# A change to a kernel

A Trainium2 kernel in raw Bass. Each change is traced through the code before it is run; then its result is given, and at the end why.

## The inputs

From the reference program:

~~~python
D_MODEL = 1024
BATCH = 1
SEQ = 2048
DEPTH = 2
N_MIXERS = 3
HEAD_DIM = 64
N_HEADS = D_MODEL // HEAD_DIM
MIX_WIDTH = N_HEADS * HEAD_DIM
Q_BLOCK = 128
ROPE_THETA = 10000.0
NEG_INF = -1e30
PLE_DIM = 256
MAX_POS_OFFSET = 4096
DEEPNORM_ALPHA = (2 * DEPTH) ** 0.25
DEEPNORM_BETA = (8 * DEPTH) ** -0.25
LN_EPS = 1e-5
RMS_EPS = 1e-6
SWA_WINDOW = 128
SWA_KV_HEADS = 4
SWA_GROUP = N_HEADS // SWA_KV_HEADS
SWA_KV = SWA_KV_HEADS * HEAD_DIM
SWA_IN = MIX_WIDTH + 2 * SWA_KV + MIX_WIDTH
MLA_Q_LORA = 384
MLA_KV_LORA = 256
MLA_NOPE = 64
MLA_ROPE = 32
MLA_V = 64
MLA_IN = MLA_Q_LORA + MLA_KV_LORA + MLA_ROPE + MIX_WIDTH
NSA_KV_GROUPS = 4
NSA_GROUP = N_HEADS // NSA_KV_GROUPS
NSA_KV = NSA_KV_GROUPS * HEAD_DIM
CMP_BLOCK = 32
CMP_STRIDE = 16
SEL_BLOCK = 64
N_SEL = 8
SEL_Q_BLOCK = 32
SEL_FORCE = 1e9
NSA_WINDOW = 512
PHI_HIDDEN = 256
NSA_IN = MIX_WIDTH + 6 * NSA_KV + 3 * N_HEADS + MIX_WIDTH
kernel_name = 'hybrid_swa_mla_nsa_deepnorm'
def setup_inputs(seed: int = 0) -> dict:
    key = jax.random.key(seed)
    ks = list(jax.random.split(key, 40))
    def nrm(shape, scale):
        return jax.random.normal(ks.pop(), shape, jnp.float32) * scale
    def gain(shape):
        return 1.0 + nrm(shape, 0.02)
    x = nrm((BATCH, SEQ, D_MODEL), 1.0)
    p = nrm((DEPTH, BATCH, SEQ, PLE_DIM), 1.0)
    positions = (jax.random.randint(ks.pop(), (BATCH, 1), 0, MAX_POS_OFFSET, dtype=jnp.int32)
                 + jnp.arange(SEQ, dtype=jnp.int32)[None, :]).astype(jnp.int32)
    return {
        'x': x,
        'p': p,
        'positions': positions,
        'w_out': nrm((DEPTH, MIX_WIDTH, D_MODEL), MIX_WIDTH ** -0.5 * DEEPNORM_BETA),
        'ln_g': gain((DEPTH, D_MODEL)),
        'ln_b': nrm((DEPTH, D_MODEL), 0.02),
        'pe_gate': nrm((DEPTH, D_MODEL, D_MODEL), D_MODEL ** -0.5),
        'pe_proj': nrm((DEPTH, PLE_DIM, D_MODEL), PLE_DIM ** -0.5),
        'l0_w_in': nrm((D_MODEL, SWA_IN), D_MODEL ** -0.5),
        'l0_sinks': nrm((N_HEADS,), 0.5),
        'l1_w_in': nrm((D_MODEL, MLA_IN), D_MODEL ** -0.5),
        'l1_q_norm': gain((MLA_Q_LORA,)),
        'l1_kv_norm': gain((MLA_KV_LORA,)),
        'l1_w_uq': nrm((MLA_Q_LORA, N_HEADS * (MLA_NOPE + MLA_ROPE)), MLA_Q_LORA ** -0.5),
        'l1_w_ukv': nrm((MLA_KV_LORA, N_HEADS * (MLA_NOPE + MLA_V)), MLA_KV_LORA ** -0.5),
        'l2_w_in': nrm((D_MODEL, NSA_IN), D_MODEL ** -0.5),
        'l2_cmp_pos': nrm((CMP_BLOCK, HEAD_DIM), 0.1),
        'l2_phi_k1': nrm((CMP_BLOCK * HEAD_DIM, PHI_HIDDEN), (CMP_BLOCK * HEAD_DIM) ** -0.5),
        'l2_phi_k2': nrm((PHI_HIDDEN, HEAD_DIM), PHI_HIDDEN ** -0.5),
        'l2_phi_v1': nrm((CMP_BLOCK * HEAD_DIM, PHI_HIDDEN), (CMP_BLOCK * HEAD_DIM) ** -0.5),
        'l2_phi_v2': nrm((PHI_HIDDEN, HEAD_DIM), PHI_HIDDEN ** -0.5),
        'l3_w_in': nrm((D_MODEL, SWA_IN), D_MODEL ** -0.5),
        'l3_sinks': nrm((N_HEADS,), 0.5),
    }
def setup_inputs(seed=0):
    import zlib
    import numpy as np
    out = dict(_drawn_inputs(seed))
    spreads = {}
    factors = {'l0_sinks': 8.0, 'l1_q_norm': 8.0, 'l1_kv_norm': 8.0, 'l1_w_uq': 3.231}
    for name, (base, spread) in spreads.items():
        noise = np.random.default_rng([zlib.crc32(name.encode()), seed]).standard_normal(out[name].shape)
        drawn = base * np.exp(spread * noise) if base else spread * noise
        out[name] = __import__('jax').numpy.asarray(drawn.astype(out[name].dtype))
    for name, factor in factors.items():
        out[name] = (out[name] * factor).astype(out[name].dtype)
    return out
~~~

## The kernel

This version passes the check below. Parts that the changes do not touch are left out, as marked.

~~~python
import numpy as np
import concourse.bass as bass
from concourse import mybir
from concourse.alu_op_type import AluOpType as ALU
ACT = mybir.ActivationFunctionType
AX = mybir.AxisListType
F32 = mybir.dt.float32
F32R = mybir.dt.float32r
BF16 = mybir.dt.bfloat16
I32 = mybir.dt.int32
P = 128
D_MODEL = 1024
SEQ = 2048
DEPTH = 2
HEADS = 16
HEAD_DIM = 64
KV_HEADS = 4
GROUP = HEADS // KV_HEADS
Q_LORA = 384
KV_LORA = 256
ROPE = 32
NOPE = 64
PLE = 256
ALPHA = (2 * DEPTH) ** 0.25
# ... lines 25 to 27 left out
TC = 512
NTC = SEQ // TC
# ... lines 30 to 35 left out
def wait(eng, sem, value):
    if isinstance(value, int) and value <= 0:
        return
    eng.wait_ge(sem, value)
def repeat(eng, count, body, last_apart=False):
# ... lines 41 to 44 left out
    elif end > 2:
# ... lines 46 to 49 left out
def bcast(row, n):
    return row.partition_broadcast(n)
def tile_of(parts, i, tok):
    return (parts[:, i, tok] if isinstance(i, int) else parts[:, bass.ds(i, 1), tok].rearrange(
        "p o t -> p (o t)")).bitcast(F32)
class Scope:
    def __init__(self, nc, ctx, name):
        self.nc, self.ctx, self.name, self.sems = nc, ctx, name, []
# ... lines 58 to 62 left out
    def sb(self, name, shape, dt=F32):
        return self.ctx.enter_context(self.nc.sbuf_tensor(f"{self.name}_{name}", shape, dt))
    def ps(self, name, shape, dt=F32):
        return self.ctx.enter_context(self.nc.psum_tensor(f"{self.name}_{name}", shape, dt))
    def sem(self, name):
        sem = self.nc.alloc_semaphore(f"{self.name}_{name}")
        if not name.split("_")[-1].startswith("stored"):
# ... lines 70 to 88 left out
def gemm_phase(nc, consts, name, xs, w, segments, tables=None, v=None, prep=None, stats=None, key_rope=None,
               constants=False):
    from contextlib import ExitStack
    with ExitStack() as ctx:
        s = Scope(nc, ctx, name)
        pairs = sum(n for _, n, _ in segments)
        kinds = {kind for kind, _, _ in segments}
        kcs = [xs[0][1], xs[-1][1]]
        small = kcs[0] < KD
        hi, lo, pieces = [], [], []
        for x, (src, kc, _) in enumerate(xs):
            hi.append(s.sb(f"xh{x}", [P, kc, SEQ], F32R))
            lo.append(s.sb(f"xl{x}", [P, kc, SEQ], F32R))
            width = 2 if kc % 2 == 0 else 1
            pieces += [(x, t, k, width) for t in range(NTC) for k in range(0, kc, width)]
        pieces.sort(key=lambda p: (p[1], -p[0], p[2]))
        need = [[max(n for n, p in enumerate(pieces) if p[1] == t and p[0] == x) + 1 for t in range(NTC)]
                for x in range(len(xs))]
        need = [need[0], need[-1]]
        hi, lo = [hi[0], hi[-1]], [lo[0], lo[-1]]
# ... lines 109 to 116 left out
        inner = [n for n, piece in enumerate(pieces) if prep and piece[0] == 0]
        rings = [(members, [s.sb(f"ring{r}{b}", [P, 2, TC]) for b in range(size)])
                 for r, (members, size) in enumerate(((outer, 1 if prep else 2), (inner, 2 if small else 3)))
# ... lines 120 to 137 left out
        banks = [[s.ps(f"bank{b}{t}", [P, TC]) for t in range(NTC)] for b in range(2)]
# ... lines 139 to 155 left out
                s.sem(n) for n in ("pos_in", "freq_in", "tab_steps", "tab_args", "tab_done", "tab_stored"))
        if "rope" in kinds:
            rope_out = [[s.sb(f"rope{r}{n}", [P, TC], F32R) for n in range(4)] for r in range(sets)]
        if kinds & {"raw", "silu", "resid", "gate"}:
            out_f = [s.sb(f"out_f{b}", [P, TC]) for b in range(2)]
        if kinds & {"silu", "gate"}:
            sig = s.sb("sig", [P, NTC, TC] if "gate" in kinds else [P, 1, TC])
# ... lines 163 to 169 stand in the diff
            out_h = [s.sb(f"out_h{b}", [P, SEQ], F32R) for b in range(2)]
            out_l = [s.sb(f"out_l{b}", [P, SEQ], F32R) for b in range(2)]
        if stats:
            square = s.sb("square", [P, TC])
            n_rows = len({row for g in stats["rows"].values() for row, _ in g if row is not None})
            sums = [s.sb(f"sums{r}", [P, SEQ]) for r in range(n_rows)]
            squared, added, sums_zero, row_sum, row_out, row_stored = (
                s.sem(n) for n in ("squared", "added", "sums_zero", "row_sum", "row_out", "row_stored"))
            row_items = [(r, t) for t in range(NTC) for r in range(n_rows)]
        if prep:
            cols = prep["cols"]
            n_src = len(prep["sources"])
            fold = [s.sb(f"fold{n}", [P, cols]) for n in range(n_src)]
            work = [s.sb(f"work{n}", [P, cols]) for n in range(1 if prep["kind"] == "divide" else 3)]
# ... lines 184 to 190 stand in the diff
                n_fac = 2 if prep["kind"] == "layer" else 1
                chunk_fac = [[sig[:, 2 * b + n, :] for n in range(n_fac)] for b in range(2)] if "gate" in kinds else [
                    [s.sb(f"fac{b}{n}", [P, TC]) for n in range(n_fac)] for b in range(2)]
                factor_in = [s.sem(f"factor_in{b}") for b in range(2)]
                gain = s.sb("gain", [P, kcs[0]])
                bias = s.sb("bias", [P, kcs[0]]) if prep["kind"] == "layer" else None
                gain_in, x_centred = s.sem("gain_in"), s.sem("x_centred")
            x_scaled = s.sem("x_scaled")
            own = [sum(1 for q in pieces[:n] if q[0] == 0) for n in range(len(pieces) + 1)]
# ... lines 200 to 206 stand in the diff
            v_src, v_cols, v_dst = v
            kc_v = kcs[0]
            v_parts = -(-v_cols // TC)
            v_n = v_cols // v_parts
            v_heads = v_n // HEAD_DIM
            shared = kc_v * v_cols == both
            wv_raw, wv_hi, wv_lo = (w_raw_t, w_hi_t, w_lo_t) if shared else (
# ... lines 214 to 234 left out
        starts = [sum(n for _, n, _ in segments[:g]) for g in range(len(segments))]
        def stores_of(g):
            kind, n, _ = segments[g]
            sems = seg_sems[g]
            if kind == "rope":
                return [(sems[f"stored{r}"], 64 * NTC * n // sets) for r in range(sets)]
            if kind == "split":
                return [(sems[f"stored{b}"], 32 * n) for b in range(2)]
            return [(sems[f"stored{b}"], 16 * NTC // 2 * n * (1 if kind == "gate" else 2)) for b in range(2)]
        tables_at = tables["at"] if making else next(
            (g for g, (kind, _, _) in enumerate(segments) if kind == "rope"), None)
        def staging(g):
            return segments[g][0] if segments[g][0] in ("rope", "split") else "whole"
        def each_pair(eng, body, first_tables):
            for g, (kind, n, _) in enumerate(segments):
                end = g == len(segments) - 1
                def one(li, g=g, n=n, end=end):
                    follows = not (end and isinstance(li, int) and li == n - 1)
                    if isinstance(li, int) and li == 0 and eng is not nc.sync:
# ... lines 254 to 256 left out
                    if g == tables_at and isinstance(li, int) and li == 0:
                        first_tables()
                    body(g, li, li + starts[g], follows)
                repeat(eng, n, one, last_apart=end)
        def product_of(i, b, t):
            return 2 * t + b if isinstance(i, int) and i == 0 else i * 8 + b * 4 + t
        two_pi = 2 * np.pi
        c1 = 6.28125
        c2 = float(np.floor((two_pi - c1) * 2 ** 20) / 2 ** 20)
        c3 = float(two_pi - c1 - c2)
# ... lines 267 to 273 stand in the diff
                    sp.dma_start(fold[n][:], src).then_inc(fold_in, 16)
                if prep["kind"] != "divide":
# ... lines 276 to 281 stand in the diff
                sp.dma_start(wv_raw[:], v_src).then_inc(v_in, 16)
            if key_rope:
                for tile, rows_ in ((kra, key_rope[0][0:half]), (krb, key_rope[0][half:ROPE]),
                                    (kr_cos, tables["src"][0][0:half]), (kr_sin, tables["src"][1][0:half])):
                    sp.dma_start(tile[:], kr_spread(rows_)).then_inc(kr_in, 16)
            def store_factors():
                sp.wait_ge(fold_done, 1)
                for n, (dst, src) in enumerate(zip(prep["folded"], prep["order"])):
                    sp.dma_start(dst, work[src][:]).then_inc(fold_stored, 16)
                sp.wait_ge(fold_stored, 16 * len(prep["folded"]))
            def factors(n, x, t, k, width):
# ... lines 293 to 296 left out
                if prep["kind"] == "divide":
                    rows_ = prep["rows"].rearrange("(k e o) t -> e o k t", e=2, o=1)
                    if own[n] >= nf:
                        sp.wait_ge(x_scaled, own[n] - nf + 1)
                    for e in range(2):
                        sp.dma_start(factor[own[n] % nf][e * HEAD_DIM:(e + 1) * HEAD_DIM, 0:width, :],
                                     bcast(rows_[e, 0, k:k + width, t * TC:(t + 1) * TC], HEAD_DIM)
                                     ).then_inc(factor_in[own[n] % nf], 16)
                elif k == 0:
                    if t >= 2:
                        sp.wait_ge(x_scaled, own[need[0][t - 2]])
                    for q in range(n_fac):
                        sp.dma_start(chunk_fac[t % 2][q][:], bcast(prep["rows"][q, t * TC:(t + 1) * TC], P)
# ... lines 310 to 312 left out
                if n >= nx:
                    sp.wait_ge(x_in[n % nx], 16 * (n // nx))
                src = xs[x][0].rearrange("(k p) t -> p k t", p=P)
                if xs[x][2]:
                    ring_free(sp, n)
                sp.dma_start(raw_of(n),
                             src[:, k:k + width, t * TC:(t + 1) * TC]).then_inc(x_in[n % nx], 16)
            for n in range(len(pieces)):
# ... lines 321 to 326 stand in the diff
            def table_traffic():
                if not making:
                    return
                for sem, value in stores_of(tables_at - 1):
                    sp.wait_ge(sem, value)
                if stats:
                    sp.wait_ge(squared, 2 * NTC * segments[0][1])
                for t in range(NTC):
                    if t:
                        sp.wait_ge(tab_steps, TAB_STEPS * (t - 1) + 1)
                    sp.dma_start(pos_raw, bcast(tables["positions"][t * TC:(t + 1) * TC], P)
                                 ).then_inc(pos_in, 16)
                if "dst" in tables:
# ... lines 340 to 348 stand in the diff
                        sp.dma_start(w_raw[b], w[b][i + 1]).then_inc(w_in[b], 16)
                elif v and shared:
                    for b in range(2):
                        sp.wait_ge(w_lo_ok[b], pairs)
                        sp.dma_start(v_half(wv_raw, b), v_src[:, b * both // 2:(b + 1) * both // 2]
                                     ).then_inc(v_in, 16)
                for b in range(2):
                    for t in range(NTC):
# ... lines 357 to 366 stand in the diff
                                         out_f[t % 2][:]).then_inc(sems[f"stored{t % 2}"], 16)
                        elif kind == "gate" and b == 1:
                            sp.wait_ge(sems["ready"], m + 1)
                            sp.dma_start(arg["dst"].rearrange("(r p) t -> r p t", p=P)[li, :, tok],
                                         out_f[t % 2][:]).then_inc(sems[f"stored{t % 2}"], 16)
                        elif kind == "split" and t == NTC - 1:
                            sp.wait_ge(sems["ready"], n + 1)
                            for q, tile in ((0, out_h[b]), (1, out_l[b])):
                                sp.dma_start(arg["dst"][q][li * 2 + b], tile[:].bitcast(F32)
                                             ).then_inc(sems[f"stored{b}"], 16)
                        elif kind == "rope" and b == 1:
                            sp.wait_ge(sems["ready"], m + 1)
                            for h in range(2):
                                for q in range(2):
                                    sp.dma_start(arg["dst"][q][h, li, :, tok],
# ... lines 382 to 406 left out
            for g in range(len(segments)):
# ... lines 408 to 413 left out
        def _(act):
            def split_w(b, i):
                act.wait_ge(w_in[b], (i + 1) * 16)
                wait(act, product, product_of(0, b, NTC - 1) + 1 if isinstance(i, int) and i == 1
                     else i * 8 - 4 + b * 4)
                act.copy(w_hi[b], w_raw[b]).then_inc(w_hi_ok[b], 1)
            if prep and prep["kind"] != "divide":
                act.wait_ge(fold_root, 1)
# ... lines 422 to 428 stand in the diff
                    act.wait_ge(x_scaled, own[n] + 1)
                else:
                    act.wait_ge(x_in[n % nx], 16 * (n // nx + 1))
                if prep and x == 0 and prep["kind"] == "layer":
                    for j in range(width):
                        op = act.activation(high[:, j, :], raw[:, j, :], ACT.Identity, bias=bias[:, k + j:k + j + 1])
# ... lines 435 to 440 stand in the diff
                    act.wait_ge(product, 8 * pairs - 4 + 4 * b)
                    act.copy(v_half(wv_hi, b), v_half(wv_raw, b)).then_inc(v_w_hi, 1)
                else:
                    act.wait_ge(v_in, 16)
                    act.copy(wv_hi[:], wv_raw[:]).then_inc(v_w_hi, 1)
            if v and not shared:
                split_v(0)
            def table_sines():
                for t in range(NTC if making else 0):
                    tok = slice(t * TC, (t + 1) * TC)
                    act.wait_ge(tab_args, t + 1)
                    act.activation(sin[:, tok], td[:], ACT.Sin)
                    act.activation(cos[:, tok], ta[:], ACT.Sin).then_inc(tab_done, 1)
# ... lines 454 to 460 stand in the diff
                        if kind in ("raw", "silu", "split") or (kind == "gate" and b == 0):
                            act.wait_ge(product, product_of(i, b, t) + 1)
                        if kind == "raw":
                            wait(act, sems[f"stored{t % 2}"], (li * 4 + b * 2 + t // 2) * 16)
                            if stats and g in stats["rows"]:
                                wait(act, added, n)
                            act.copy(out_f[t % 2][:], banks[b][t][:]).then_inc(sems["ready"], 1)
                            act.wait_ge(sems["ready"], n + 1)
                            act.sem_inc(bank_free[b], 1)
                            if stats and g in stats["rows"]:
                                act.activation(square[:], out_f[t % 2][:], ACT.Square).then_inc(squared, 1)
                        elif kind == "resid":
                            act.wait_ge(sems["ready"], n + 1)
                            wait(act, added, n * 2)
                            act.activation(square[:], out_f[t % 2][:], ACT.Square).then_inc(squared, 1)
                        elif kind == "silu":
                            wait(act, sems["ready"], n)
                            act.activation(sig[:, 0, :], banks[b][t][:], ACT.Sigmoid).then_inc(sems["sig"], 1)
                        elif kind == "split":
                            if t == 0:
                                wait(act, sems[f"stored{b}"], li * 32)
                            act.copy(out_h[b][:, t * TC:(t + 1) * TC], banks[b][t][:]).then_inc(sems["hi"], 1)
                        elif kind == "gate" and b == 0:
                            wait(act, sems["prod"], 0 if isinstance(li, int) and li == 0 else m - 3)
                            act.activation(sig[:, t, :], banks[0][t][:], ACT.Sigmoid).then_inc(sems["sig"], 1)
                        elif kind == "rope" and b == 1:
                            wait(act, sems[f"stored{t % sets}"], (li * (NTC // sets) + t // sets) * 64)
                            act.wait_ge(sems["sum_a"], m + 1)
                            act.copy(rope_out[t % sets][0][:], temps[t % sets][0][:]).then_inc(sems["hi_a"], 1)
# ... lines 490 to 496 stand in the diff
            if v:
                for n, (h, blk) in enumerate(v_items):
                    act.wait_ge(v_prod, n + 1)
                    grp = n // v_group
                    if n % v_group == 0 and grp >= 2:
                        act.wait_ge(v_stored[grp % 2], 16 * (grp // 2))
                    act.copy(v_out[grp % 2][:, :, n % v_group, 0, :],
                             banks[(n // 4) % 2][n % 4][:, 0:v_n].rearrange("p (h d) -> p h d", d=HEAD_DIM)
                             ).then_inc(v_hi, 1)
            if stats:
                for n, (r, t) in enumerate(row_items):
                    act.wait_ge(row_sum, n + 1)
                    act.copy(sums[r][0:1, t * TC:(t + 1) * TC], banks[0][n % 4][0:1, :]).then_inc(row_out, 1)
        @block.vector
        def _(dve):
            vec = nc.vector
            def split_w(b, i):
                dve.wait_ge(w_hi_ok[b], i + 1)
                vec.tensor_tensor(w_lo[b], w_raw[b], w_hi[b].bitcast(F32),
                                  ALU.subtract).then_inc(w_lo_ok[b], 1)
            def fold_factors():
# ... lines 518 to 524 left out
                if prep["kind"] == "divide":
# ... lines 526 to 530 left out
                if prep["kind"] == "layer":
# ... lines 532 to 538 left out
                vec.tensor_scalar(work[1][:], work[1][:], prep["eps"], None, ALU.add).then_inc(fold_root, 1)
# ... lines 540 to 542 left out
            if prep:
                fold_factors()
            def scale(n, x, t, k, width):
                if not prep or x != 0 or prep["kind"] == "divide":
                    return
                if prep["kind"] == "layer":
# ... lines 549 to 559 left out
            def lower(n, x, t, k, width):
                dve.wait_ge(x_hi, n + 1)
                low, high = at_piece(lo, pieces[n]), at_piece(hi, pieces[n]).bitcast(F32)
                raw = ready_of(n)
                if prep and x == 0 and prep["kind"] == "layer":
                    for j in range(width):
                        op = vec.scalar_tensor_tensor(low[:, j, :], raw[:, j, :], bias[:, k + j:k + j + 1],
                                                      high[:, j, :], ALU.add, ALU.subtract)
                else:
                    op = vec.tensor_tensor(low, raw, high, ALU.subtract)
                op.then_inc(x_lo, 1)
# ... lines 571 to 581 stand in the diff
                if shared:
                    vec.tensor_tensor(v_half(wv_lo, b), v_half(wv_raw, b), v_half(wv_hi, b).bitcast(F32),
                                      ALU.subtract).then_inc(v_w_lo, 1)
                else:
                    vec.tensor_tensor(wv_lo[:], wv_raw[:], wv_hi[:].bitcast(F32),
                                      ALU.subtract).then_inc(v_w_lo, 1)
            if v and not shared:
                split_v(0)
            def table_angles():
# ... lines 591 to 601 left out
                for t in range(NTC):
# ... lines 603 to 605 left out
                    step(vec.tensor_scalar(tb[:], ang, float(1 / two_pi), None, ALU.mult))
# ... lines 607 to 616 left out
                    vec.tensor_scalar(ta[:], tb[:], -1.0, float(np.pi / 2), ALU.mult, ALU.add).then_inc(tab_args, 1)
                dve.wait_ge(tab_done, NTC)
            def rotate(sems, i, m, t):
                a, c = banks[0][t], banks[1][t]
                tok = slice(t * TC, (t + 1) * TC)
                dve.wait_ge(product, product_of(i, 1, t) + 1)
                wait(dve, sems["ready"], m - (sets - 1))
                for out, x, table in zip(temps[t % sets], (a, c, c, a), (cos, sin, cos, sin)):
                    vec.tensor_tensor(out[:], x[:], table[:, tok], ALU.mult).then_inc(sems["steps"], 1)
                dve.wait_ge(sems["steps"], m * 4 + 4)
                dve.sem_inc(bank_free[0], 1)
                dve.sem_inc(bank_free[1], 1)
            def lower_parts(sems, m, t):
                out, (first, _, second, _) = rope_out[t % sets], temps[t % sets]
                dve.wait_ge(sems["hi_a"], m + 1)
                vec.tensor_tensor(out[1][:], first[:], out[0][:].bitcast(F32), ALU.subtract)
                dve.wait_ge(sems["hi_b"], m + 1)
                vec.tensor_tensor(out[3][:], second[:], out[2][:].bitcast(F32), ALU.subtract
                                  ).then_inc(sems["ready"], 1)
# ... lines 636 to 642 stand in the diff
                        tok = slice(t * TC, (t + 1) * TC)
                        if kind == "silu":
                            dve.wait_ge(sems["sig"], n + 1)
                            wait(dve, sems[f"stored{t % 2}"], (li * 4 + b * 2 + t // 2) * 16)
                            vec.tensor_tensor(out_f[t % 2][:], banks[b][t][:], sig[:, 0, :], ALU.mult
                                              ).then_inc(sems["ready"], 1)
                            dve.wait_ge(sems["ready"], n + 1)
                            dve.sem_inc(bank_free[b], 1)
                        elif kind == "split":
                            dve.wait_ge(sems["hi"], n + 1)
                            vec.tensor_tensor(out_l[b][:, tok], banks[b][t][:], out_h[b][:, tok].bitcast(F32),
                                              ALU.subtract).then_inc(sems["ready"], 1)
                            dve.wait_ge(sems["ready"], n + 1)
# ... lines 656 to 665 stand in the diff
                        elif kind == "gate" and b == 1:
                            dve.wait_ge(sems["sig"], m + 1)
                            dve.wait_ge(product, product_of(i, 1, t) + 1)
                            wait(dve, sems["part"], m)
                            vec.tensor_tensor(prod[:], banks[1][t][:], sig[:, t, :], ALU.mult
                                              ).then_inc(sems["prod"], 1)
                            dve.wait_ge(sems["prod"], m + 1)
                            dve.sem_inc(bank_free[0], 1)
                            dve.sem_inc(bank_free[1], 1)
                            wait(dve, sems["ready"], m)
                            vec.tensor_tensor(part[:], prod[:], tile_of(lo[0], i, tok), ALU.add
                                              ).then_inc(sems["part"], 1)
                        elif kind == "rope" and b == 1:
                            rotate(sems, i, m, t)
                            if sets == 1:
                                lower_parts(sems, m, t)
                            else:
                                if t:
                                    lower_parts(sems, m - 1, t - 1)
# ... lines 685 to 691 stand in the diff
            if v:
                for n, (h, blk) in enumerate(v_items):
                    dve.wait_ge(v_hi, n + 1)
                    out = v_out[(n // v_group) % 2]
                    vec.tensor_tensor(out[:, :, n % v_group, 1, :],
                                      banks[(n // 4) % 2][n % 4][:, 0:v_n].rearrange(
                                          "p (h d) -> p h d", d=HEAD_DIM),
                                      out[:, :, n % v_group, 0, :].bitcast(F32), ALU.subtract).then_inc(v_ready, 1)
        @block.tensor
        def _(pe):
            def body(i):
                first = isinstance(i, int) and i == 0
                order = [(b, t) for t in range(NTC) for b in range(2)] if first else [
                    (b, t) for b in range(2) for t in range(NTC)]
                for b, t in order:
                    if t == 0:
                        pe.wait_ge(w_lo_ok[b], i + 1)
                    wait(pe, bank_free[b], 0 if first else i * 4 + (t - 3))
                    tok = slice(t * TC, (t + 1) * TC)
                    for k in range(kcs[b]):
                        if first and (k == 0 or ready_at(b, t, k) != ready_at(b, t, k - 1)):
                            pe.wait_ge(x_lo, ready_at(b, t, k))
                        at = slice(k * P, (k + 1) * P)
                        nc.tensor.matmul(banks[b][t][:], w_hi[b][:, at], hi[b][:, k, tok],
                                         start=(k == 0), stop=False)
                        nc.tensor.matmul(banks[b][t][:], w_hi[b][:, at], lo[b][:, k, tok],
                                         start=False, stop=False)
                        last = nc.tensor.matmul(banks[b][t][:], w_lo[b][:, at], hi[b][:, k, tok],
# ... lines 720 to 722 left out
            if v:
                pe.wait_ge(v_w_lo, 2 if shared else 1)
                for n, (h, blk) in enumerate(v_items):
# ... lines 726 to 729 left out
                    out = banks[(n // 4) % 2][n % 4][:, 0:v_n]
                    tok = slice(blk * P, (blk + 1) * P)
                    for k in range(kc_v):
                        at = slice(k * v_cols + h * v_n, k * v_cols + (h + 1) * v_n)
                        nc.tensor.matmul(out, hi[0][:, k, tok], wv_hi[:, at], start=(k == 0), stop=False)
                        nc.tensor.matmul(out, hi[0][:, k, tok], wv_lo[:, at], start=False, stop=False)
                        last = nc.tensor.matmul(out, lo[0][:, k, tok], wv_hi[:, at],
                                                start=False, stop=(k == kc_v - 1))
                    last.then_inc(v_prod, 1)
            if stats:
                pe.wait_ge(bank_free[0], 4 * pairs)
                for n, (r, t) in enumerate(row_items):
                    if stats["last_adds"]:
                        pe.wait_ge(added, stats["adds"] - 2 * (NTC - 1 - t))
                    elif n == 0:
# ... lines 745 to 747 left out
                    nc.tensor.matmul(banks[0][n % 4][0:1, :], consts["ones"][:, 0:1],
                                     sums[r][:, t * TC:(t + 1) * TC], start=True, stop=True).then_inc(row_sum, 1)
        @block.gpsimd
        def _(pool):
# ... lines 752 to 758 left out
            if prep and prep["kind"] in ("divide", "layer"):
                for n, (x, t, k, width) in enumerate(pieces):
# ... lines 761 to 765 left out
                    if prep["kind"] == "divide":
                        m = own[n]
                        pool.wait_ge(factor_in[m % nf], 32 * (m // nf + 1))
                        pool.tensor_tensor(scaled, raw, factor[m % nf][:, 0:width, :], ALU.mult).then_inc(x_scaled, 1)
# ... lines 770 to 788 left out
            def body(g, li, i, follows):
                kind, _, arg = segments[g]
                sems = seg_sems[g]
                for b in range(2):
                    for t in range(NTC):
                        n = li * 8 + b * 4 + t
                        m = li * 4 + t
                        tok = slice(t * TC, (t + 1) * TC)
                        if kind == "resid":
                            (row_s, _), (row_q, _) = stats["rows"][g]
                            wait(pool, added, n * 2)
                            pool.wait_ge(sems["ready"], n + 1)
                            pool.tensor_tensor(sums[row_s][:, tok], sums[row_s][:, tok], out_f[t % 2][:], ALU.add
                                               ).then_inc(added, 1)
                            pool.wait_ge(squared, n + 1)
                            pool.tensor_tensor(sums[row_q][:, tok], sums[row_q][:, tok], square[:], ALU.add
                                               ).then_inc(added, 1)
                        elif kind == "raw":
                            row = stats["rows"][g][li * 2 + b][0]
                            pool.wait_ge(squared, n + 1)
                            if row is None:
                                pool.sem_inc(added, 1)
                            else:
                                pool.tensor_tensor(sums[row][:, tok], sums[row][:, tok], square[:], ALU.add
                                                   ).then_inc(added, 1)
                                pool.wait_ge(added, n + 1)
                        elif kind == "gate" and b == 1:
                            pool.wait_ge(sems["part"], m + 1)
                            wait(pool, sems[f"stored{t % 2}"], (li * 2 + t // 2) * 16)
                            pool.tensor_tensor(out_f[t % 2][:], part[:], tile_of(hi[0], i, tok), ALU.add
                                               ).then_inc(sems["ready"], 1)
                        elif kind == "rope" and b == 1:
# ... lines 821 to 826 left out
            if stats and "raw" in kinds:
                for li in range(segments[0][1]):
                    body(0, li, li, True)
            elif kinds & {"resid", "gate", "rope"}:
                for g, (kind, n, _) in enumerate(segments):
                    if kind in ("resid", "gate", "rope"):
                        repeat(pool, n, lambda li, g=g: body(g, li, li + starts[g], True))
def attention_phase(nc, consts, name, cfg):
    from contextlib import ExitStack
    with ExitStack() as ctx:
# ... lines 837 to 854 left out
        zeros = s.sb("zeros", [P, TC if any(st["first"] and st["last"] for st in steps[0]) else P])
# ... lines 856 to 891 left out
        def alone(st):
            return st["first"] and st["last"]
        def operations(st):
            return (0 if st["first"] and not alone(st) else 1) + (1 if st["second"] and st["off"] else 0)
        for unit_steps in steps:
            for k, st in enumerate(unit_steps):
                st["second"] = k > 0 and unit_steps[k - 1]["first"] and not st["first"]
# ... lines 899 to 902 left out
        def sums_using(it, b, k):
            return sums(it, b, k + 1 if steps[b][k]["first"] and not alone(steps[b][k]) else k)
# ... lines 905 to 915 left out
        def is_first(it, b):
            return isinstance(it, int) and it == 0 and b == 0
# ... lines 918 to 940 left out
        def is_end(it):
            return isinstance(it, int) and it == its
        tail = lag + 3
        @block.sync
        def _(sp):
            def load_high(it, b):
                if not (isinstance(it, int) and it == 0):
# ... lines 948 to 950 left out
            def load_low(it, b):
                u = unit(it, b)
                if sinks is not None and b == 0:
                    if not is_first(it, b):
                        sp.wait_ge(sink_e_ok, u)
                    sp.dma_start(sink_q[:], sinks[it * GROUP:(it + 1) * GROUP].partition_broadcast(P)
                                 if isinstance(it, int) else
# ... lines 958 to 962 left out
                for n, (dst, src) in enumerate(cfg["load_b"](it, b, q_lo[b], k_lo[b], vals[b])):
                    if n == cfg["n_load_b"] - 1 and not (isinstance(it, int) and it == 0):
# ... lines 965 to 980 left out
            def store(it, b, c):
# ... lines 982 to 985 left out
                sp.dma_start(cfg["den_dst"](it, b, c), cfg["row"](den_row[c % 2])
# ... lines 987 to 990 left out
            def body(it):
                for b in range(2):
                    follows = b == 0 or not (isinstance(it, int) and it == its - 1)
                    nxt, prev = next_of(it, b), prev_of(it, b)
                    if follows:
# ... lines 996 to 999 left out
                    if follows:
# ... lines 1001 to 1004 left out
                    for c in range(1, chunks - 1):
                        load_gate(it, b, c)
                        store(it, b, c - 1)
                        if follows and c == cfg["max_after_chunk"]:
# ... lines 1009 to 1019 left out
        def _(pe):
# ... lines 1021 to 1045 left out
            def weigh(it, b, k):
# ... lines 1047 to 1050 left out
                if st["first"] and not (is_first(it, b) and c < 2):
# ... lines 1052 to 1056 left out
                mm(out, v, p_hi[buf(b, k)][:, off:TC], st["first"], False)
# ... lines 1058 to 1076 left out
            def body(it):
                for b in range(2):
                    follows = b == 0 or not (isinstance(it, int) and it == its - 1)
# ... lines 1080 to 1082 left out
                    for k, st in enumerate(steps[b]):
# ... lines 1084 to 1088 left out
                        out = cfg["split"](bank[:, off:TC])
# ... lines 1090 to 1100 left out
                        if follows:
# ... lines 1102 to 1110 left out
        def _(act):
# ... lines 1112 to 1138 left out
            def body(it):
                for b in range(2):
                    follows = b == 0 or not (isinstance(it, int) and it == its - 1)
                    for k, st in enumerate(steps[b]):
# ... lines 1143 to 1155 left out
                        if follows and k == last_at[b] + 3:
# ... lines 1157 to 1162 left out
        def _(dve):
# ... lines 1164 to 1216 left out
            def body(it):
                for b in range(2):
                    follows = b == 0 or not (isinstance(it, int) and it == its - 1)
                    nxt = next_of(it, b)
                    for k, st in enumerate(steps[b]):
                        n = step0(it, b) + k
                        off = st["off"]
                        if follows:
# ... lines 1225 to 1231 left out
                        if follows:
# ... lines 1233 to 1241 left out
        def _(pool):
# ... lines 1243 to 1257 left out
            def body(it):
                for b in range(2):
                    for k, st in enumerate(steps[b]):
# ... lines 1261 to 1268 left out
                        elif st["second"]:
# ... lines 1270 to 1274 left out
                        elif not st["first"]:
# ... lines 1276 to 1282 left out
def swa_config(q, k, v, gates, out, dens, sinks, sink_exps):
    half_b = NB // 2
    steps, items = [], []
    for b in range(2):
        st, it = [], []
        for c in range(half_b):
            own = c + b
            blks = ([(own - 1, "prev_t")] if own > 0 else []) + [(own, "causal_t")]
            for n, (kb, mask) in enumerate(blks):
                st.append(dict(chunk=c, k=kb, v=kb, off=0, mask=mask, first=n == 0, last=n == len(blks) - 1))
# ... lines 1293 to 1298 left out
    def tok(b):
# ... lines 1300 to 1305 left out
    def keys(it, b, tile, part):
        t0, n = tok(b)
# ... lines 1308 to 1313 left out
    def load_b(it, b, q_lo, k_lo, vals):
        yield from queries(it, b, q_lo, 1)
        yield from keys(it, b, k_lo, 1)
        t0, n = tok(b)
# ... lines 1318 to 1321 left out
    return dict(rows=HEAD_DIM, q_cols=SEQ * GROUP // 2, k_cols=(half_b + 1) * P, v_blocks=half_b + 1,
# ... lines 1323 to 1328 left out
                split=lambda bank: bank.rearrange("p (j t) -> p j t", j=GROUP),
                max_row=lambda row: row.rearrange("o (n t) -> o n t", t=P),
                row=lambda tile: tile[:].rearrange("o (j t) -> o j t", j=GROUP),
# ... lines 1332 to 1336 left out
def mla_config(q_nope, q_rope, k_nope, k_rope, v, gates, out, dens):
    steps, items, gather = [], [], []
    for c in range(NTC):
        for kb in range(4 * c + 4):
            off = max(0, kb - 4 * c) * P
            steps.append(dict(chunk=c, k=kb, v=kb, off=off, mask="causal_t" if kb >= 4 * c else None,
                              first=kb == 0, last=kb == 4 * c + 3))
# ... lines 1344 to 1366 left out
    return dict(rows=NOPE + ROPE, q_cols=SEQ, k_cols=SEQ, v_blocks=NB, scale=MLA_SCALE, iterations=HEADS // 2,
                chunks=NTC, steps=[steps, steps], items=[items, items], sinks=None, max_cols=len(items),
# ... lines 1369 to 1372 left out
                q_view=lambda tile, c, off: tile[:, c * TC + off:(c + 1) * TC], split=lambda bank: bank,
                max_row=lambda row: row.rearrange("o (n t) -> o n t", t=P), row=lambda tile: tile[:],
                den_dst=lambda it, b, c: dens.rearrange("(h o) t -> h o t", o=1)[
                    it * 2 + b, :, c * TC:(c + 1) * TC],
                max_after_chunk=NTC - 2)
def build(nc, a, out):
    from contextlib import ExitStack
    ctx = ExitStack()
    with ctx:
# ... lines 1382 to 1394 left out
        def close_layer(layer, x, attn, sources, dst):
            summed, sums = dram(f"sum{layer}", [D_MODEL, SEQ]), dram(f"sums{layer}", [2, SEQ])
            inv = dram(f"inv{layer}", [HEADS, SEQ])
            gemm_phase(nc, consts, f"wo{layer}", [(attn, KD, False)], [a[f"w_out{layer}_{b}"] for b in range(2)],
                       [("resid", KD // 2, dict(old=x, dst=summed))],
                       prep=dict(kind="divide", cols=HEADS * SEQ // P, sources=[spread(d) for d in sources],
                                 folded=[spread(inv)], order=[0], rows=inv),
                       stats=dict(rows={0: [(0, False), (1, True)]}, adds=2 * KD * NTC, last_adds=True, dst=sums))
            factors = dram(f"factors{layer}", [2, SEQ])
            gemm_phase(nc, consts, f"pe{layer}", [(summed, KD, False), (a[f"p{layer}"], PLE // P, True)],
                       [a[f"pe_gate{layer}"], a[f"pe_proj{layer}"]], [("gate", KD, dict(dst=dst))],
                       prep=dict(kind="layer", cols=SEQ // P, sources=[spread(sums[n:n + 1]) for n in range(2)],
# ... lines 1407 to 1427 left out
        gemm_phase(nc, consts, "in1", [(x1, KD, False)], [a["w_in1_0"], a["w_in1_1"]],
                   [("raw", len(latent) // 2, dict(dst=c1)), ("silu", 4, dict(dst=z1))],
                   tables=dict(positions=a["positions"], freq=a["freq1"], at=1, dst=mla_tables),
                   stats=dict(rows={0: latent}, adds=len(latent) * NTC, last_adds=False,
# ... lines 1432 to 1434 left out
        gemm_phase(nc, consts, "uq", [(c1[0:Q_LORA], nq, False)], [a["w_uq_0"], a["w_uq_1"]],
                   [("split", 1, dict(dst=[d[0:2] for d in qn])), ("rope", 2, dict(dst=qr)),
                    ("split", 3, dict(dst=[d[2:] for d in qn]))], tables=dict(src=mla_tables),
                   prep=rms("rms_q", sums1[0:1], a["q_norm"]), key_rope=(c1[Q_LORA:Q_LORA + ROPE], kr))
        kn, v1 = parts("kn", [HEADS // 2, P, SEQ]), dram("v1", [HEADS, P, NB, P])
        gemm_phase(nc, consts, "ukv", [(c1[Q_LORA + P:], nkv, False)], [a["w_uk_0"], a["w_uk_1"]],
                   [("split", 4, dict(dst=kn))], v=(a["w_uv"], HEADS * HEAD_DIM, v1),
                   prep=rms("rms_kv", sums1[1:2], a["kv_norm"]))
# ... lines 1443 to 1448 left out
def lay_out(x, p, positions, w_out, ln_g, ln_b, pe_gate, pe_proj, l0_w_in, l0_sinks, l1_w_in, l1_q_norm,
# ... lines 1450 to 1464 left out
    def rotary(first, heads, dim, stride=None):
        stride, half = stride or dim, dim // 2
        per = P // half
        return np.concatenate([first + (g + np.arange(per))[:, None] * stride + s * half + np.arange(half)
# ... lines 1469 to 1504 left out
~~~

## The check

Each version is built for the chip and then run in the instruction-level simulator with its race detector on. The run must end, and the outputs must be finite and agree with the reference within bounds. A version can fail by a data race, a semaphore race, a deadlock, NaN or inf, wrong values, a read of memory that it has not written, or a refusal by the build. The simulator fills memory that was never written with NaN and refuses most reads of bytes that still belong to an earlier tile.

## Change 1, to the kernel above

~~~diff
--- before.py
+++ after.py
@@ -163,7 +163,7 @@
         if making:
             pos, ang, pos_raw = out_f[0][:], sig[:, 0, :], out_f[1][:].bitcast(I32)
         if "resid" in kinds:
-            old = s.sb("old", [P, TC])
+            old = [s.sb(f"old{b}", [P, TC]) for b in range(2)]
         if "gate" in kinds:
             prod, part = rings[0][1][0][:, 0, :], rings[0][1][0][:, 1, :]
         if "split" in kinds:
@@ -184,7 +184,7 @@
             fold_in, fold_steps, fold_root, fold_done, fold_stored = (
                 s.sem(n) for n in ("fold_in", "fold_steps", "fold_root", "fold_done", "fold_stored"))
             if prep["kind"] == "divide":
-                nf = 3
+                nf = 2
                 factor = [s.sb(f"factor{b}", [P, 2, TC]) for b in range(nf)]
                 factor_in = [s.sem(f"factor_in{b}") for b in range(nf)]
             else:
@@ -200,7 +200,7 @@
         seg_sems = [{n: s.sem(f"seg{g}_{n}") for n in {
             "rope": ("steps", "sum_a", "sum_b", "hi_a", "hi_b", "ready") + ("stored0", "stored1")[:sets],
             "raw": ("ready", "stored0", "stored1"), "silu": ("sig", "ready", "stored0", "stored1"),
-            "split": ("hi", "ready", "stored0", "stored1"), "resid": ("old", "ready", "stored0", "stored1"),
+            "split": ("hi", "ready", "stored0", "stored1"), "resid": ("old0", "old1", "ready", "stored0", "stored1"),
             "gate": ("sig", "prod", "part", "ready", "stored0", "stored1")}[kind]}
             for g, (kind, _, _) in enumerate(segments)]
         if v:
@@ -267,7 +267,7 @@
         magic = 1.5 * 2 ** 23
         @block.sync
         def _(sp):
-            for b in range(2):
+            def load_first(b):
                 sp.dma_start(w_raw[b], w[b][0]).then_inc(w_in[b], 16)
             if prep:
                 for n, src in enumerate(prep["sources"]):
@@ -276,6 +276,9 @@
                     sp.dma_start(gain[:], prep["gain"]).then_inc(gain_in, 16)
                     if bias is not None:
                         sp.dma_start(bias[:], prep["bias"]).then_inc(gain_in, 16)
+            load_first(0)
+            if prep:
+                load_first(1)
             if making:
                 sp.dma_start(freq[:], tables["freq"]).then_inc(freq_in, 16)
             if v and not shared:
@@ -321,6 +324,8 @@
                 load_pieces(n)
                 if prep:
                     factors(n, *pieces[n])
+                elif n == 0:
+                    load_first(1)
             if tables and not making:
                 for tile, src in ((cos, tables["src"][0]), (sin, tables["src"][1])):
                     sp.dma_start(tile[:], src).then_inc(tab_in, 16)
@@ -340,9 +345,15 @@
                     sp.wait_ge(tab_done, NTC)
                     for tile, dst in ((cos, tables["dst"][0]), (sin, tables["dst"][1])):
                         sp.dma_start(dst, tile[:]).then_inc(tab_stored, 16)
+            def load_old(g, n, row, t):
+                wait(sp, seg_sems[g]["ready"], n - 1)
+                sp.dma_start(old[t % 2][:], segments[g][2]["old"].rearrange("(r p) t -> r p t", p=P)[
+                    row, :, t * TC:(t + 1) * TC]).then_inc(seg_sems[g][f"old{t % 2}"], 16)
             def body(g, li, i, follows):
                 kind, _, arg = segments[g]
                 sems = seg_sems[g]
+                if kind == "resid" and isinstance(li, int) and li == 0:
+                    load_old(g, 0, 0, 0)
                 if follows:
                     for b in range(2):
                         sp.wait_ge(w_lo_ok[b], i + 1)
@@ -357,10 +368,9 @@
                         n = li * 8 + b * 4 + t
                         m = li * 4 + t
                         tok = slice(t * TC, (t + 1) * TC)
-                        if kind == "resid":
-                            wait(sp, sems["ready"], n)
-                            sp.dma_start(old[:], arg["old"].rearrange("(r p) t -> r p t", p=P)[i * 2 + b, :, tok]
-                                         ).then_inc(sems["old"], 16)
+                        n_place, n_last = b * 4 + t, segments[g][1] * 8 - 1
+                        if kind == "resid" and (follows or n != n_last):
+                            load_old(g, n + 1, i * 2 + (n_place + 1) // NTC, (t + 1) % NTC)
                         if kind in ("raw", "silu", "resid"):
                             sp.wait_ge(sems["ready"], n + 1)
                             sp.dma_start(arg["dst"].rearrange("(r p) t -> r p t", p=P)[li * 2 + b, :, tok],
@@ -422,7 +432,8 @@
                 act.activation(work[1][:], work[1][:], ACT.Sqrt).then_inc(fold_steps, 1)
                 act.wait_ge(gain_in, 16 if bias is None else 32)
             split_w(0, 0)
-            split_w(1, 0)
+            if prep:
+                split_w(1, 0)
             for n, (x, t, k, width) in enumerate(pieces):
                 raw, high = ready_of(n), at_piece(hi, pieces[n])
                 if prep and x == 0:
@@ -435,6 +446,8 @@
                 else:
                     op = act.copy(high, raw)
                 op.then_inc(x_hi, 1)
+                if not prep and n == 0:
+                    split_w(1, 0)
             def split_v(b):
                 if shared:
                     act.wait_ge(v_in, 32)
@@ -454,7 +467,10 @@
             def body(g, li, i, follows):
                 kind, _, arg = segments[g]
                 sems = seg_sems[g]
+                first = isinstance(i, int) and i == 0
                 for b in range(2):
+                    if first and follows:
+                        split_w(b, 1)
                     for t in range(NTC):
                         n = li * 8 + b * 4 + t
                         m = li * 4 + t
@@ -490,7 +506,8 @@
                             act.wait_ge(sems["sum_b"], m + 1)
                             act.copy(rope_out[t % sets][2][:], temps[t % sets][2][:]).then_inc(sems["hi_b"], 1)
                     if follows:
-                        split_w(b, i + 1)
+                        if not first:
+                            split_w(b, i + 1)
                     elif v and shared:
                         split_v(b)
             each_pair(act, body, table_sines)
@@ -571,11 +588,14 @@
             if prep and prep["kind"] != "divide":
                 dve.wait_ge(gain_in, 16 if bias is None else 32)
             split_w(0, 0)
-            split_w(1, 0)
+            if prep:
+                split_w(1, 0)
             for n in range(len(pieces)):
                 scale(n, *pieces[n])
                 if n:
                     lower(n - 1, *pieces[n - 1])
+                if not prep and n == 1:
+                    split_w(1, 0)
             lower(len(pieces) - 1, *pieces[-1])
             def split_v(b):
                 dve.wait_ge(v_w_hi, b + 1)
@@ -636,7 +656,10 @@
             def body(g, li, i, follows):
                 kind, _, arg = segments[g]
                 sems = seg_sems[g]
+                first = isinstance(i, int) and i == 0
                 for b in range(2):
+                    if first and follows:
+                        split_w(b, 1)
                     for t in range(NTC):
                         n = li * 8 + b * 4 + t
                         m = li * 4 + t
@@ -656,10 +679,10 @@
                             dve.sem_inc(bank_free[b], 1)
                         elif kind == "resid":
                             dve.wait_ge(product, product_of(i, b, t) + 1)
-                            dve.wait_ge(sems["old"], (n + 1) * 16)
+                            dve.wait_ge(sems[f"old{t % 2}"], (li * 4 + b * 2 + t // 2 + 1) * 16)
                             wait(dve, sems[f"stored{t % 2}"], (li * 4 + b * 2 + t // 2) * 16)
                             wait(dve, added, n * 2)
-                            vec.scalar_tensor_tensor(out_f[t % 2][:], old[:], float(ALPHA), banks[b][t][:],
+                            vec.scalar_tensor_tensor(out_f[t % 2][:], old[t % 2][:], float(ALPHA), banks[b][t][:],
                                                      ALU.mult, ALU.add).then_inc(sems["ready"], 1)
                             dve.wait_ge(sems["ready"], n + 1)
                             dve.sem_inc(bank_free[b], 1)
@@ -685,7 +708,8 @@
                                 if t == NTC - 1:
                                     lower_parts(sems, m, t)
                     if follows:
-                        split_w(b, i + 1)
+                        if not first:
+                            split_w(b, i + 1)
                     elif v and shared:
                         split_v(b)
             each_pair(dve, body, table_angles)
~~~

### Trace

1. Hunks in order.
 - `old` becomes `old[0..1]`, each [P, TC].
 - `nf` goes from 3 to 2, so there are two `factor` tiles and two `factor_in` semaphores.
 - The resid semaphore `old` becomes `old0` and `old1`.
 - On sync, the initial `w_raw` loads become `load_first(b)`, placed after the prep loads. Without prep, b=1 follows piece 0.
 - `load_old` loads one tile ahead. The body's resid load becomes a load for n+1.
 - Scalar and vector: without prep, `split_w(1, 0)` moves inside the piece loop.
 - Scalar and vector bodies: for pair 0, `split_w(b, 1)` goes before the t loop of b instead of after it.
 - The DVE resid step waits on `old{t%2}` and reads `old[t % 2]`.

2. Space. A [P, TC] fp32 tile is 2 KiB per partition and a [P, 2, TC] factor is 4 KiB. The wo phase gains 2 and loses 4. Its semaphores gain one (`old1`) and lose one (`factor_in2`). Other phases allocate as before.

3. Factor ring with nf = 2. Sync waits `x_scaled >= own[n] - nf + 1` when `own[n] >= nf`.
 - At m = 0 and 1 there is no wait.
 - At m = 2 the wait is 1, so piece 0, the last reader of slot 0, is finished.
 - At m = 7 the wait is 6, so piece 5 is finished with slot 1.
 
 The pool waits `factor_in[m % nf] >= 32 * (m // nf + 1)`: 32 for m = 0 and 1, 64 for m = 2, 128 for m = 7. Two DMAs of 16 fill each use. The Trainium skill warns that two DMAs in flight on one semaphore may fill a count early. Here the wait demands the full 32 of the pair, and the next pair on that slot is issued only after the pool has multiplied, so no later increment can help meet the earlier wait.

 Could the shorter ring deadlock? `factors(n)` waits only for piece n-2, whose raw data and factor were issued earlier on sync. Some pool waits are in left-out lines, but they do not depend on `nf` in anything printed.

4. Initial weights with prep. Sync issues fold sources, gain and bias, then w_raw[0] and w_raw[1], before the pieces. The scalar fold waits `fold_root` and `gain_in`, both fed without the weights, and then `split_w(0,0)` and `split_w(1,0)` wait `w_in[b] >= 16`. `store_factors` waits `fold_done`, which vector produces ahead of its splits. No cycle forms.

5. Initial weights without prep. Sync order is w_raw[0], piece 0, w_raw[1], piece 1 and onward.
 - Scalar: `split_w(0,0)`, piece 0, `split_w(1,0)`. The product value is 0*8-4+4 = 0, which `wait` skips, while `w_in[1] >= 16` is met by the load already issued.
 - Vector: `split_w(0,0)`, then at n=1 `lower(0)` and `split_w(1,0)`, waiting `w_hi_ok[1] >= 1`.
 
 Would one piece only leave b=1 never split on vector? `pieces` covers NTC = 4 chunks, so n = 1 exists. PE needs `w_lo_ok[1] >= 1` at its second group and waits for it explicitly.

6. Early `split_w(b, 1)`, b = 0. Scalar waits `w_in[0] >= 32` and product >= product_of(0,0,3)+1 = 7. PE order in pair 0 is (0,0),(1,0),…,(0,3),(1,3), so the seventh product is (0,3), the last reader of w_hi[0] and w_lo[0]. Matmuls complete in program order according to the Trainium skill, hence 7 means all of b=0 is finished.

 Question: can PE reach 7 while scalar evacuates nothing? In pair 0 the bank wait is `0 if first`, which `wait` skips. There are eight banks and all `x_lo` increments precede the vector body. PE runs through all eight without evacuation, so the wait is met.

 `w_in[0] >= 32` needs sync's body 0, which waits only `w_lo_ok[b] >= 1` before `sp.dma_start(w_raw[b], w[b][i + 1])`. In a resid phase the new `load_old(g, 0, 0, 0)` ahead of it waits for -1, which is skipped.

7. Early `split_w(1, 1)`. Scalar reaches it after its b=0 tiles and waits product >= 8. Vector reaches it after its own b=0 tiles and waits `w_hi_ok[1] >= 2`. By kind:
 - silu: scalar b=0 waits `ready`, which vector b=0 makes before its b=1 split.
 - raw: scalar waits `added`, from the pool, and `stored`, from sync; vector's b=0 loop does nothing.
 - split: vector b=0 follows `hi`; neither needs b=1 work.
 - gate and rope: all vector output work is in b=1, and scalar's b=0 in pair 0 waits only product (gate) or nothing (rope).
 - resid: vector b=0 needs `added` from the pool, which needs `squared` from scalar b=0, already past its split of b=0.
 
 Every dependency goes backwards, so no mutual wait appears.

8. Overwrites in step 6. Scalar writes w_hi[b] for pair 1 while vector's pair-0 split may have read it: PE's product came after `w_lo_ok[b]`, which orders that read. Vector writes w_lo[b] after `w_hi_ok[b] >= 2`, itself after product 7 or 8. Sync refills w_raw[b] after `w_lo_ok[b]`. At pair 1 sync waits `w_lo_ok[b] >= 2`, as the count from one split per pair requires. `if not first` prevents a second split, so counts stay i+1.

9. Segment ends. In uq segment 0 has one pair; `follows` is true because it is not the end segment, so pair 1 is split early there as well. In the making phases the tables sit at segment 1 or later (`stores_of(tables_at - 1)`), after pair 0.

10. `load_old` rows and values. KD//2 = 4 pairs, n = 0..31. Before pair 0, row 0 and t=0 load old[0] with no wait. Then, inside tile n, tile n+1 loads after `ready >= n`.
 - n=0: tile 1, row 0, t=1, wait 0.
 - n=3: row (3+1)//4 = 1, t=0, wait 3.
 - n=7: row 0+8//4 = 2, t=0, the first row of pair 1.
 - Pair 2, n=20 (b=1, t=0): tile 21, row 4+5//4 = 5, t=1.
 - n=30: tile 31, row 6+1 = 7, t=3.
 - n=31: `follows` is false and n equals n_last = 31, so no load.
 
 A looped pair has i at most 2, and row i*2+2 is then at most 6, inside eight rows.

11. Slot reuse of `old`. Tile n+1 overwrites slot (n+1)%2, last read by tile n-1, whose DVE step sets `ready` to n. `load_old` waits exactly (n+1)-1 = n. The parity of n equals that of t, since li*8 and b*4 are even.
 
 DVE waits (li*4+b*2+t//2+1)*16: n=0 gives 16 on old0, n=3 gives 32 on old1, n=31 gives (12+2+1+1)*16 = 256 on old1, the sixteenth load. One DMA per slot is in flight, so the count is unambiguous.

 Does the prefetch stall sync's stores? It waits `ready >= n`, which sync already passed when storing tile n-1.

12. Operands. The DVE step reads `old[t % 2][:]` in SBUF and one PSUM bank, the same kinds as before. Each `old` slot is filled by DMA ahead of its read under the same index. The residual source is not this phase's destination `summed`, so reading a tile ahead meets no fresh write.

13. Weighing. No step left a fault open. The riskiest new access is the one-ahead DMA into `old`, closed by `wait(sp, seg_sems[g]["ready"], n - 1)`; next is the early w_hi overwrite, closed by the product wait of 7 or 8. What remains is the left-out loop helper and ring waits. The forecast is that the version passes.

Verdict before the run: it passes the check (chance of passing: 91 in 100).

### Result

The version passed the check.

## Why change 1 passed

A near version deadlocked:

~~~text
DeadlockException: Deadlock detected!
simulate(): machine quiescent with 15 timeline(s) still parked — deadlock:
  Core 0: DVE waits for ACT, ACT waits for SP, SP waits for DVE.
  The program has branches, so an instruction said to be still to come may never run.
  Core 0: DVE is stuck at I-746 (TensorTensor, kernel.py:602): in0_v_w_hi (Sem147) is 0 and must be >= 1. ACT I-405 (TensorCopy, k
~~~

From that version to this one:

~~~diff
--- before.py
+++ after.py
@@ -506,6 +506,7 @@
                             act.wait_ge(sems["sum_b"], m + 1)
                             act.copy(rope_out[t % sets][2][:], temps[t % sets][2][:]).then_inc(sems["hi_b"], 1)
-                    if follows and not first:
-                        split_w(b, i + 1)
+                    if follows:
+                        if not first:
+                            split_w(b, i + 1)
                     elif v and shared:
                         split_v(b)
@@ -707,6 +708,7 @@
                                 if t == NTC - 1:
                                     lower_parts(sems, m, t)
-                    if follows and not first:
-                        split_w(b, i + 1)
+                    if follows:
+                        if not first:
+                            split_w(b, i + 1)
                     elif v and shared:
                         split_v(b)
~~~

The change could most easily have broken at the end of each `b` loop on scalar and vector. There `elif v and shared:` must be the alternative to `if follows:` alone, so that `split_v(b)` runs only in the last pair. The version keeps `if follows:` outside and nests `if not first:` inside it, so pair 0 skips its late `split_w` and does nothing else.

The near version wrote `if follows and not first:`. In pair 0 that is false while `follows` is true, so a phase with shared v weights fell into `split_v(0)` after its b=0 tiles. DVE then waits `dve.wait_ge(v_w_hi, b + 1)`, which is the message's `in0_v_w_hi` at 0, needing 1. ACT's `split_v` begins with `act.wait_ge(v_in, 32)`. SP issues the loads behind `v_in` only in its own `elif v and shared:`, after `sp.wait_ge(w_lo_ok[b], pairs)`, which needs later vector splits. This closes the DVE, ACT, SP circle. ACT's and SP's exact waits are likely, since the message is cut off. The rule comes from the code; the message confirms it.

On a chip. No chip run of this version is shown, and a pass in the simulator leaves that open.

The trace in hindsight. The forecast was right. Step 7 came nearest to deciding it, by showing that the early splits wait only on earlier work. Step 8 saw that `if not first` "prevents a second split" but never followed the `elif v and shared:` beneath it for pair 0, so the real risk stayed unexamined; step 13 named the `old` prefetch and the w_hi overwrite instead. The counts hold when recomputed: products 7 and 8, 128 for m = 7, 256 on `old1` at n = 31. Steps 3 and 4 touch left-out pool and fold lines, and step 10's bound of i at most 2 rests on the left-out body of `repeat`. The pass settles these for the simulator; step 13's doubt about the helper is settled the same way.

To carry over. When a new condition is added to the `if` of an `if`/`elif` chain, evaluate the chain for the trip that the condition now excludes: check that it does not fall into the `elif`, and whether the waits there can be met that early.
